# A change to a kernel

A Trainium2 kernel in raw Bass. Each change is traced through the code before it is run; then its result is given, and at the end why.

## The inputs

From the reference program:

~~~python
D_MODEL = 1024
BATCH = 1
SEQ = 512
DEPTH = 1
MLA_HEADS = 8
MLA_NOPE = 64
MLA_ROPE = 32
MLA_V = 64
MLA_QK = MLA_NOPE + MLA_ROPE
MLA_Q_RANK = 384
MLA_KV_RANK = 256
ROPE_THETA = 10000.0
NSA_HEADS = 8
NSA_KV_HEADS = 2
NSA_GROUP = NSA_HEADS // NSA_KV_HEADS
NSA_HEAD_DIM = 64
N_BRANCH = 3
CMP_BLOCK = 32
CMP_STRIDE = 16
CMP_HIDDEN = 128
SEL_BLOCK = 64
SEL_TOP_N = 16
WINDOW = 512
FORCE_SCORE = 1e4
REL_BUCKETS = 32
REL_MAX_DIST = 128
D_FF = 4 * D_MODEL
Q_BLOCK = 128
SEL_Q_BLOCK = 64
EPS = 1e-6
MLA_OUT = MLA_HEADS * MLA_V
NSA_OUT = NSA_HEADS * NSA_HEAD_DIM
MIX_WIDTH = MLA_OUT + NSA_OUT
IN_SPLIT_SIZES = (MLA_Q_RANK, MLA_KV_RANK, MLA_ROPE, NSA_HEADS * NSA_HEAD_DIM,
                  2 * N_BRANCH * NSA_KV_HEADS * NSA_HEAD_DIM, N_BRANCH * NSA_HEADS)
D_IN = sum(IN_SPLIT_SIZES)
kernel_name = "hymba_mla_nsa_hybrid_block"
_drawn_inputs = setup_inputs
def setup_inputs(seed: int = 0) -> dict:
    key = jax.random.key(seed)
    ks = jax.random.split(key, 21)
    L = DEPTH
    def nrm(k, shape, scale):
        return jax.random.normal(k, shape, jnp.float32) * scale
    def gain(k, shape):
        return 1.0 + 0.01 * jax.random.normal(k, shape, jnp.float32)
    return {
        "x": nrm(ks[0], (BATCH, SEQ, D_MODEL), 1.0),
        "ln1_g": gain(ks[1], (L, D_MODEL)),
        "w_in": nrm(ks[2], (L, D_MODEL, D_IN), D_MODEL ** -0.5),
        "mla_cq_norm_g": gain(ks[3], (L, MLA_Q_RANK)),
        "mla_ckv_norm_g": gain(ks[4], (L, MLA_KV_RANK)),
        "mla_w_uq": nrm(ks[5], (L, MLA_Q_RANK, MLA_HEADS * MLA_QK), MLA_Q_RANK ** -0.5),
        "mla_w_ukv": nrm(ks[6], (L, MLA_KV_RANK, MLA_HEADS * (MLA_NOPE + MLA_V)), MLA_KV_RANK ** -0.5),
        "mla_q_gain": gain(ks[7], (L, MLA_QK)),
        "mla_k_gain": gain(ks[8], (L, MLA_QK)),
        "nsa_q_gain": gain(ks[9], (L, NSA_HEAD_DIM)),
        "nsa_k_gain": gain(ks[10], (L, N_BRANCH, NSA_HEAD_DIM)),
        "nsa_cmp_pe": nrm(ks[11], (L, 2, CMP_BLOCK, NSA_HEAD_DIM), 0.1),
        "nsa_cmp_w1": nrm(ks[12], (L, 2, CMP_BLOCK * NSA_HEAD_DIM, CMP_HIDDEN), (CMP_BLOCK * NSA_HEAD_DIM) ** -0.5),
        "nsa_cmp_w2": nrm(ks[13], (L, 2, CMP_HIDDEN, NSA_HEAD_DIM), CMP_HIDDEN ** -0.5),
        "rel_bias": nrm(ks[14], (REL_BUCKETS, NSA_HEADS), 0.5),
        "grp_norm_mla": gain(ks[15], (L, MLA_OUT)),
        "grp_norm_nsa": gain(ks[16], (L, NSA_OUT)),
        "w_o": nrm(ks[17], (L, MIX_WIDTH, D_MODEL), MIX_WIDTH ** -0.5),
        "ln2_g": gain(ks[18], (L, D_MODEL)),
        "w_up": nrm(ks[19], (L, D_MODEL, D_FF), D_MODEL ** -0.5),
        "w_down": nrm(ks[20], (L, D_FF, D_MODEL), D_FF ** -0.5),
    }
def setup_inputs(seed=0):
    import zlib
    import numpy as np
    out = dict(_drawn_inputs(seed))
    spreads = {}
    factors = {'ln1_g': 4.749,
     'mla_cq_norm_g': 8.0,
     'mla_ckv_norm_g': 7.623,
     'mla_q_gain': 8.0,
     'mla_k_gain': 8.0,
     'nsa_q_gain': 8.0,
     'nsa_k_gain': 8.0,
     'grp_norm_mla': 8.0,
     'grp_norm_nsa': 8.0,
     'ln2_g': 7.643}
    for name, (base, spread) in spreads.items():
        noise = np.random.default_rng([zlib.crc32(name.encode()), seed]).standard_normal(out[name].shape)
        drawn = base * np.exp(spread * noise) if base else spread * noise
        out[name] = __import__('jax').numpy.asarray(drawn.astype(out[name].dtype))
    for name, factor in factors.items():
        out[name] = (out[name] * factor).astype(out[name].dtype)
    return out
~~~

## The kernel

This version passes the check below. Parts that the changes do not touch are left out, as marked.

~~~python
from contextlib import ExitStack
import concourse.bass as bass
import numpy as np
from concourse import mybir
F32 = mybir.dt.float32
F32R = mybir.dt.float32r
ALU = mybir.AluOpType
ACT = mybir.ActivationFunctionType
AX = mybir.AxisListType
P = 128
D_MODEL, SEQ, D_FF = 1024, 512, 4096
NT = SEQ // P
KD = D_MODEL // P
HEADS = 8
NOPE, ROPE, QK, VD = 64, 32, 96, 64
Q_RANK, KV_RANK = 384, 256
HD = 64
CMP_BLOCK, CMP_STRIDE, CMP_HIDDEN = 32, 16, 128
N_CMP = SEQ // CMP_STRIDE - 1
NC = 32
# ... lines 21 to 36 left out
    def add(what, count, width, split=True):
# ... lines 38 to 52 left out
PIECES = weight_pieces()
PIECE_AT = {(what, i): n for n, (what, i, _, _) in enumerate(PIECES)}
SPLIT_AT = {n: m for m, n in enumerate(n for n, p in enumerate(PIECES) if p[3])}
SPLITS = list(SPLIT_AT)
RAW, RING = 3, 5
# ... lines 58 to 60 left out
VEC = NEAR + FAR
class Signal:
    def __init__(self, nc, ctx, name, known, step=1):
        self.sem = ctx.enter_context(nc.semaphore(name))
        self.name, self.known, self.step, self.count = name, known, step, 0
    def mark(self, key=0):
        self.count += self.step
        self.known[self.name, key] = self.count
        return self.sem, self.step
    def at(self, key=0):
        return self.sem, self.known.get((self.name, key), self.step)
# ... lines 72 to 81 stand in the diff
DENSE += [("nq", t) for t in range(NT)] + [("nkv", t) for t in range(NT)] + [("cmp", t) for t in range(NT)]
DENSE += [("wo", c, t) for c in range(2) for t in range(NT)]
# ... lines 84 to 97 left out
SPLIT_AFTER, SPLIT_AT_UNIT = {}, {}
_early = (("cq", NT - 1), ("ckv", NT - 1), ("uq", NT - 1, 1), ("ukv", NT - 1, 1), ("wo", 0, NT - 1))
for _m, _n in enumerate(SPLITS[RING:]):
# ... lines 101 to 109 stand in the diff
        SPLIT_AFTER.setdefault(_g, []).append(_n)
def out_of(n):
    return OUTS.index(UNITS[n][0:2])
CONST_AT, _at = {}, 0
for _name, _n in (("ident", P), ("mask", SEQ), ("rope", NT * 64), ("g_q", QK), ("g_k", QK), ("g_nq", HD), ("g_nk", 3 * HD),
# ... lines 115 to 120 left out
def build(nc, a, out, known):
    with ExitStack() as ctx:
        base = (nc.sbuf_base + 63) // 64 * 64
        top = [base]
        def place(name, cols, dt=F32, at=None, parts=P):
            off = top[0] if at is None else at
            if at is None:
                top[0] += cols * 4
            assert off + cols * 4 <= nc.sbuf_usable_end, (name, off)
            return nc.alloc_sbuf_tensor_at(name, [parts, cols], dt, offset=off)[:, :]
        def psum(name):
            return ctx.enter_context(nc.psum_tensor(name, [P, 512], F32))[:, :]
        def signal(name, step=1):
            return Signal(nc, ctx, name, known, step)
        x = place("x", NT * D_MODEL).rearrange("p (t d) -> p t d", t=NT)
        raw = place("raw", RAW * 1024).rearrange("p (s n) -> p s n", s=RAW)
        w_hi = place("w_hi", RING * 1024, F32R).rearrange("p (s n) -> p s n", s=RING)
        w_lo = place("w_lo", RING * 1024, F32R).rearrange("p (s n) -> p s n", s=RING)
        act_hi = place("act_hi", KD * SEQ, F32R).rearrange("p (k s) -> p k s", k=KD)
# ... lines 140 to 149 left out
        bias_c = place("bias_c", NT * 2 * P).rearrange("p (t g n) -> p t g n", t=NT, g=2)
        r_work = top[0]
        s_buf = place("s_buf", 2 * 512).rearrange("p (b n) -> p b n", b=2)
# ... lines 153 to 159 stand in the diff
        consts = place("consts", CONST_COLS)
        kr = place("kr", NT * ROPE).rearrange("p (t n) -> p t n", t=NT)
        gates = place("gates", NT * 24).rearrange("p (t n) -> p t n", t=NT)
# ... lines 163 to 180 left out
        taps = place("taps", 4 * SEQ, at=r_mk).rearrange("p (j s) -> p j s", j=4)
        bias_ct = place("bias_ct", 2 * SEQ, at=r_mk + 8192).rearrange("p (g s) -> p g s", g=2)
        v_diag = place("v_diag", 2 * 256, at=r_mk + 12288).rearrange("p (g n) -> p g n", g=2)
        hid_v = place("hid_v", 2 * P, at=r_mk + 14336).rearrange("p (g h c) -> p g h c", g=2, h=4)
        k_cmp = place("k_cmp", NC, at=r_mk + 15360)
        hid_k = place("hid_k", 2 * NC, at=r_mk + 15488)
        kc_row = place("kc_row", HD, at=r_mk + 15744, parts=64)
        kc_sq = place("kc_sq", HD, at=r_mk + 16000, parts=64)
# ... lines 189 to 192 left out
        gate_t = place("gate_t", SEQ, at=r_mla + 13824, parts=24)
        z_buf = place("z_buf", 3 * 2 * 2 * N_CMP, at=r_mla + 12288).rearrange("p (a b n) -> p a b n", a=3, b=2)
# ... lines 195 to 198 left out
        def const(name, parts=P):
            at, n = CONST_AT[name]
            return consts[0:parts, at:at + n]
# ... lines 202 to 204 left out
        def stat(n):
            stat_at[0] += n
            assert stat_at[0] <= 384
            return stats[:, stat_at[0] - n:stat_at[0]]
        ss_ln, rs_ln = stat(NT), stat(NT)
# ... lines 210 to 216 stand in the diff
        banks = [psum(f"bank{i}") for i in range(8)]
        D, T, S, O = banks[0:2], banks[2:4], banks[4:6], banks[6:8]
        TD = T + D
        x_in = [signal(f"x_in{t}", 16) for t in range(NT)]
        raw_in = [signal(f"raw_in{s}", 16) for s in range(RAW)]
        consts_in, gain1_in, gainc_in = signal("consts_in", 16), signal("gain1_in", 16), signal("gainc_in", 16)
        onehot_in, vec_out = signal("onehot_in", 16), signal("vec_out", 16)
        bias_in, biasc_in = signal("bias_in", 16), signal("biasc_in", 16)
        gaing_in, gain2_in, y_out = signal("gaing_in", 16), signal("gain2_in", 16), signal("y_out", 16)
        hi_done, lo_done = signal("hi_done"), signal("lo_done")
        piece_used, taps_used = signal("piece_used"), signal("taps_used")
        dense_done, turned = signal("dense_done"), signal("turned")
        scores, half_scored, mixed = signal("scores"), signal("half_scored"), signal("mixed")
        squares, copied, turn_hi = signal("squares"), signal("copied"), signal("turn_hi")
        probs, relu_done, a_hi_done = signal("probs"), signal("relu_done"), signal("a_hi_done")
        act_pt, exp_small = signal("act_pt"), signal("exp_small")
        summed, scaled, turn_lo = signal("summed"), signal("scaled"), signal("turn_lo")
        lows, dve_pt, o_used = signal("lows"), signal("dve_pt"), signal("o_used")
        dve_step, x2_done, sq_done, a_lo_done = signal("dve_step"), signal("x2_done"), signal("sq_done"), signal("a_lo_done")
        y_done = signal("y_done")
        rsqrt_done, pool_step, roped = signal("rsqrt_done"), signal("pool_step"), signal("roped")
        vec_dram = nc.dram_tensor("bias_by_distance", [HEADS, VEC], F32, kind="Internal").ap()
        def bank_of(kind, key):
            return known.get(("bank", kind, key), 0)
# ... lines 241 to 245 left out
        def used_by(n):
# ... lines 247 to 254 left out
            return dense_done.at(last_user(n))
        def up_bank(half, f):
            return ((S + O) if half == 0 else (D + T))[f % 4]
        def down_banks(half, c):
# ... lines 259 to 265 stand in the diff
            for t in range(NT):
                sp.dma_start(x[:, t, :], a["x"][t * P:(t + 1) * P, :]).then_inc(*x_in[t].mark())
            for n, (what, i, width, split) in enumerate(PIECES):
                if n >= RAW:
                    sp.wait_ge(*raw_free(n - RAW))
                sp.dma_start(raw[:, n % RAW, 0:width], a["weights"][n, :, 0:width]).then_inc(*raw_in[n % RAW].mark(n))
# ... lines 272 to 361 left out
        def _(act):
# ... lines 363 to 371 left out
            def after(group):
                for n in SPLIT_AFTER.get(group, ()):
                    split_hi(n)
            def to_hi(key, dst, cols, width):
                act.wait_ge(*turned.at(key))
                src = TD[bank_of("T", key)][:, 0:cols * width].rearrange("p (k s) -> p k s", k=cols)
                if key[0] == "mix":
                    src = backwards(src)
                act.activation(dst, src, ACT.Copy).then_inc(*turn_hi.mark(key))
# ... lines 381 to 451 left out
            def exp_unit(n):
                kind, t, h = UNITS[n]
                nk = 2 * P if kind == "cmp" else (t + 1) * P
                act.wait_ge(*lows.at(n))
                if n >= 2:
                    act.wait_ge(*turned.at(("p", n - 2)))
# ... lines 458 to 464 stand in the diff
                kind, t, h = UNITS[n]
                nk = 2 * P if kind == "cmp" else (t + 1) * P
                act.wait_ge(*turned.at(("p", n)))
                if n >= 2:
                    act.wait_ge(*mixed.at(n - 2))
                act.activation(pt_buf[:, n % 2, 0:nk], TD[bank_of("T", ("p", n))][:, 0:nk], ACT.Copy).then_inc(*act_pt.mark(n))
            def row_in(key):
                b, t = key
# ... lines 473 to 478 stand in the diff
                two = (b, t - 2) if t >= 2 else ("nq", NT - 2 + t) if b == "nkv" else None
                if two:
                    act.wait_ge(*scaled.at(two))
                if b == "nq":
                    act.activation(square, bank, ACT.Square).then_inc(*squares.mark(key))
                    act.activation(raw_row[:, j, :], bank, ACT.Copy).then_inc(*copied.mark(key))
                else:
                    src = bank.rearrange("p (b v n) -> p b v n", b=2, v=2)
                    two_b = lambda r: r[:, 0:256].rearrange("p (b n) -> p b n", b=2)
# ... lines 488 to 494 stand in the diff
                if n - 1 >= 0 and n - 1 < last:
# ... lines 496 to 509 stand in the diff
                if i >= 0:
                    act.wait_ge(*squares.at(("mix", i // NT, i % NT)))
                act.activation(square, src, ACT.Square, accum_out=ss_mix[:, g * NT + t:g * NT + t + 1]).then_inc(*squares.mark(("mix", g, t)))
            for n in range(N_MLA, N_MLA + 3):
                if (n - 3) % 2 == 0:
                    pt_out(n - 3)
# ... lines 516 to 549 stand in the diff
                    act.wait_ge(*o_used.at(("cmp", t)))
                    mix_square(1, t)
                done = n - 10
                if done >= N_MLA and UNITS[done][0] == "cmp":
# ... lines 554 to 587 left out
        def _(dve):
# ... lines 589 to 593 left out
            def after(group):
                for n in SPLIT_AFTER.get(group, ()):
                    split_lo(n)
# ... lines 597 to 626 left out
                dve.tensor_copy(bias_vec[:, lo:hi], TD[bank_of("T", ("vec", j))][0:8, 0:hi - lo]).then_inc(*dve_step.mark(f"vec{j}"))
# ... lines 628 to 697 left out
            def pt_out(n):
                kind, t, h = UNITS[n]
                nk = 2 * P if kind == "cmp" else (t + 1) * P
                dve.wait_ge(*turned.at(("p", n)))
                if n >= 2:
                    dve.wait_ge(*mixed.at(n - 2))
                dve.tensor_copy(pt_buf[:, n % 2, 0:nk], TD[bank_of("T", ("p", n))][:, 0:nk]).then_inc(*dve_pt.mark(n))
# ... lines 705 to 711 stand in the diff
                    dve.wait_ge(*dve_step.at(("den", t)))
                dve.tensor_scalar(d, d, 1e-30, None, ALU.max).then_inc(*dve_step.mark(("d1", kind, t)))
                dve.wait_ge(*dve_step.at(("d1", kind, t)))
                dve.reciprocal(r, d).then_inc(*dve_step.mark(("d2", kind, t)))
# ... lines 716 to 733 left out
            def nsa_sum(key):
                b, t = key
                n = 8 if b == "nq" else 4
                dve.wait_ge(*squares.at(key))
                dve.tensor_reduce(ss_row[:, 8 * (t % 2):8 * (t % 2) + n], square[:, 0:n * HD].rearrange("p (h n) -> p h n", h=n),
                                  AX.X, ALU.add).then_inc(*summed.mark(key))
            def nsa_row(key):
# ... lines 741 to 757 left out
                else:
                    gain = const("g_nk")[:, HD:3 * HD].rearrange("p (b n) -> p b n", b=2).unsqueeze(2).to_broadcast([P, 2, 2, HD])
                    dve.tensor_tensor(fin[:, 0:256].rearrange("p (b g n) -> p b g n", b=2, g=2), row.rearrange("p (b g) n -> p b g n", b=2),
                                      gain, ALU.mult).then_inc(*scaled.mark(key))
            def nsa_turned(key):
                b, t = key
                k = 4 if b == "nq" else 2
                dve.wait_ge(*turned.at(key))
# ... lines 766 to 771 stand in the diff
                    pt_out(n - 3)
# ... lines 773 to 823 stand in the diff
                    i = g * NT + t - 2
                    if i >= 0:
                        dve.wait_ge(*turned.at(("mix", i // NT, i % NT)))
                src = o_mla[:, t, :] if g == 0 else o_nsa[:, t % 2, :]
                dve.scalar_tensor_tensor(mix_row[:, (g * NT + t) % 2, :], src, rs_mix[:, g * NT + t:g * NT + t + 1],
                                         gain_grp[:, 512 * g:512 * g + 512], ALU.mult, ALU.mult).then_inc(*dve_step.mark(("mixrow", g, t)))
# ... lines 830 to 896 stand in the diff
                done = n - 5
                if done >= N_MLA and done < last:
                    kind, t, h = UNITS[done]
                    if kind == "cmp" or h == HEADS - 1:
# ... lines 901 to 915 left out
                    dve.tensor_tensor(xs, D[bank_of("D", key)], xs, ALU.add).then_inc(*x2_done.mark((c, t)))
# ... lines 917 to 944 left out
        def _(pe):
            bank_users = {"D": [], "T": []}
            def take(kind, key, freed_by):
                users = bank_users[kind]
                if len(users) >= 2:
                    sig, k = users[-2]
                    pe.wait_ge(*sig.at(k))
                known["bank", kind, key] = len(users) % 2
                users.append((sig_key := freed_by))
                return (D if kind == "D" else T)[(len(users) - 1) % 2]
# ... lines 955 to 967 left out
            def turn(key, tiles, freed_by, kind="T", step=P):
                bank = take(kind, key, freed_by)
                if kind == "D":
                    known["bank", "T", key] = 2 + known["bank", "D", key]
                for i, tile in enumerate(tiles):
                    k, m = tile.shape
                    ins = pe.transpose(bank[0:m, i * step:i * step + k], tile, ident[0:k, 0:k])
                ins.then_inc(*turned.mark(key))
# ... lines 976 to 980 left out
            def project(block_, t, pieces=range(4)):
                n = BLOCK_COLS[block_]
                key = (block_, t)
                if pieces[0] == 0:
                    take("D", key, (copied, key))
                dst = D[known["bank", "D", key]][:, 0:n]
                if block_ == "cq":
                    pe.wait_ge(*turn_lo.at(("ln1", t, 1)))
                for i in pieces:
                    h, l = piece(block_, i)
                    for j in range(2):
                        k = 2 * i + j
                        ins = three(dst, (act_hi[:, k, t * P:(t + 1) * P], act_lo[:, k, t * P:(t + 1) * P]), n,
                                    (h[:, j * n:(j + 1) * n], l[:, j * n:(j + 1) * n]), k == 0, k == KD - 1)
                    if i < 3 and t == NT - 1:
                        used(ins, block_, i)
                if pieces[-1] == 3:
                    ins.then_inc(*dense_done.mark(key))
# ... lines 999 to 1067 left out
            def mix_unit(n):
# ... lines 1069 to 1075 left out
                if kind == "cmp":
                    for g in range(2):
                        ins = pe.matmul(bank[:, 256 * g:256 * g + 256], pt_buf[:, n % 2, g * P:(g + 1) * P], v_diag[:, g, :], start=True, stop=True)
                else:
                    for j in range(t + 1):
                        v = m_v[:, j, h * VD:(h + 1) * VD] if kind == "mla" else \
                            n_v[:, j, int(kind == "win"), HD * (h // 4):HD * (h // 4) + HD]
                        ins = pe.matmul(bank[:, 64 * h:64 * h + 64], pt_buf[:, n % 2, j * P:(j + 1) * P], v, start=j == 0, stop=j == t)
                ins.then_inc(*mixed.mark(n))
            def turn_nsa(key):
                b, t = key
                pe.wait_ge(*scaled.at(key))
                turn(key, [o_nsa[:, t % 2, k * P:(k + 1) * P] for k in range(4 if b == "nq" else 2)], (dve_step, ("turned", key)))
            for half in range(2):
                pe.wait_ge(*copied.at(("turned", ("ukv", NT - 1, half))))
# ... lines 1091 to 1161 stand in the diff
                    mix_unit(n - 4)
                if n - 9 >= N_MLA and n - 9 < last and UNITS[n - 9][0] == "cmp":
                    turn_mix(1, UNITS[n - 9][1])
            for c in range(2):
                for t in range(NT):
# ... lines 1167 to 1170 left out
                    for i in range(4):
                        h, l = piece("wo", 4 * c + i)
                        for j in range(2):
                            k = 2 * i + j
                            ins = three(dst, (act_hi[:, k, t * P:(t + 1) * P], act_lo[:, k, t * P:(t + 1) * P]), 512,
# ... lines 1176 to 1237 left out
    return np.eye(P, dtype=np.float32), mask, rope.reshape(P, -1), onehot
# ... lines 1239 to 1265 left out
    w2 = v["nsa_cmp_w2"][0].transpose(1, 0, 2).reshape(P, -1)
# ... lines 1267 to 1275 left out
    known = {}
    for _ in range(2):
        nc = bacc.Bacc("TRN2", target_bir_lowering=False, num_devices=1)
        ins = {k: nc.dram_tensor(k, x.shape, mybir.dt.from_np(x.dtype), kind="ExternalInput").ap() for k, x in arrays.items()}
# ... lines 1280 to 1283 left out
~~~

## The check

Each version is built for the chip and then run in the instruction-level simulator with its race detector on. The run must end, and the outputs must be finite and agree with the reference within bounds. A version can fail by a data race, a semaphore race, a deadlock, NaN or inf, wrong values, a read of memory that it has not written, or a refusal by the build. The simulator fills memory that was never written with NaN and refuses most reads of bytes that still belong to an earlier tile.

## Change 1, to the kernel above

~~~diff
--- before.py
+++ after.py
@@ -72,10 +72,13 @@
 UNITS = [("mla", t, h) for t in range(NT) for h in range(HEADS)]
 N_MLA = len(UNITS)
 for _t in range(NT):
-    UNITS += [("sel", _t, h) for h in range(HEADS)]
-    UNITS += [("win", _t, h) for h in range(HEADS)]
-    UNITS += [("cmp", _t, 0)]
-OUTS = [("mla", t) for t in range(NT)] + [(b, t) for t in range(NT) for b in ("sel", "win", "cmp")]
+    UNITS += [(b, _t, h) for b in ("sel", "win") for h in range(HEADS)]
+    UNITS += {0: [], 1: [("cmp", 0, 0), ("cmp", 1, 0)]}.get(_t, [("cmp", _t, 0)])
+OUTS = list(dict.fromkeys(u[0:2] for u in UNITS))
+ROWS = [(b, t) for b in ("nq", "nkv", "cmp") for t in range(NT)]
+def unit_of(row, piece_):
+    return 2 * (4 * row + piece_) // 3
+ROW_END = [unit_of(r, 3) for r in range(len(ROWS))]
 DENSE = [("cq", t) for t in range(NT)] + [("ckv", t) for t in range(NT)]
 DENSE += [("uq", t, c) for t in range(NT) for c in range(2)]
 DENSE += [("ukv", t, c) for t in range(NT) for c in range(2)]
@@ -101,9 +104,9 @@
     _g = last_user(SPLITS[_m])
     _what = PIECES[_n][0]
     if _what == "wo" and PIECES[_n][1] < RING:
-        SPLIT_AT_UNIT.setdefault(N_MLA + 5 + 3 * PIECES[_n][1], []).append(_n)
+        SPLIT_AT_UNIT.setdefault(N_MLA + 20 + 3 * PIECES[_n][1], []).append(_n)
     elif _g in (("nq", NT - 1), ("nkv", NT - 1)):
-        SPLIT_AT_UNIT.setdefault(4 * (3 if _g[0] == "nq" else 7) + 1 + PIECES[SPLITS[_m]][1], []).append(_n)
+        SPLIT_AT_UNIT.setdefault(1 + unit_of(ROWS.index(_g), PIECES[SPLITS[_m]][1]), []).append(_n)
     elif _g in _early:
         SPLIT_AFTER.setdefault(DENSE[DENSE.index(_g) - 1], []).append(_n)
     else:
@@ -153,7 +156,9 @@
         p_buf = place("p_buf", 2 * 512).rearrange("p (b n) -> p b n", b=2)
         pt_buf = place("pt_buf", 2 * 512).rearrange("p (b n) -> p b n", b=2)
         r_temp = top[0]
-        raw_row = place("raw_row", 2 * 512).rearrange("p (b n) -> p b n", b=2)
+        raw_all = place("raw_row", 2 * 512)
+        raw_row = raw_all.rearrange("p (b n) -> p b n", b=2)
+        raw_cmp = raw_all.rearrange("p (t n) -> p t n", t=NT)
         square = place("square", 512)
         r_onsa = top[0]
         o_nsa = place("o_nsa", 2 * 512).rearrange("p (b n) -> p b n", b=2)
@@ -210,7 +215,7 @@
         ss_c, rs_c, ss_kr = stat(2 * NT), stat(2 * NT), stat(NT)
         ss_row, rs_row = stat(16), stat(16)
         neg_max = stat(8 * 2)
-        den, rden = stat(8 * 3), stat(8 * 3)
+        den, rden = stat(8 * 4), stat(8 * 4)
         half_neg = stat(8)
         ss_mix, rs_mix = stat(2 * NT), stat(2 * NT)
         pe_col, kc_ss, kc_rs = stat(2), stat(1), stat(1)
@@ -259,7 +264,6 @@
             return (D + T) if (half + c) % 2 == 0 else (S + O)
         def backwards(tiles):
             return tiles[:, :, ::-1]
-        nsa_rows = [(b, t) for b in ("nq", "nkv") for t in range(NT)]
         block = ctx.enter_context(nc.Block())
         @block.sync
         def _(sp):
@@ -458,7 +462,7 @@
                 if kind == "cmp":
                     act.activation(p_buf[:, n % 2, 0:nk], s_buf[:, n % 2, 0:nk], ACT.Exp, scale=-1.0).then_inc(*probs.mark(n))
                 else:
-                    m, d = (h + 8 * out_of(n)) % 16, h + 8 * (out_of(n) % 3)
+                    m, d = (h + 8 * out_of(n)) % 16, h + 8 * (out_of(n) % 4)
                     act.activation(p_buf[:, n % 2, 0:nk], s_buf[:, n % 2, 0:nk], ACT.Exp, scale=-1.0,
                                    bias=neg_max[:, m:m + 1], accum_out=den[:, d:d + 1]).then_inc(*probs.mark(n))
             def pt_out(n):
@@ -473,6 +477,11 @@
                 act.wait_ge(*dense_done.at(key))
                 bank = D[bank_of("D", key)]
                 j = t % 2
+                if b == "cmp":
+                    act.wait_ge(*scaled.at(("nkv", NT - 2 + t // 2)))
+                    act.activation(raw_cmp[:, t, :], bank[:, 0:256], ACT.Copy).then_inc(*copied.mark(("raw", t)))
+                    act.activation(gates[:, t, :], bank[:, 256:280], ACT.Exp, scale=-1.0).then_inc(*copied.mark(key))
+                    return
                 before = (b, t - 1) if t else ("nq", NT - 1) if b == "nkv" else None
                 if before:
                     act.wait_ge(*summed.at(before))
@@ -488,7 +497,6 @@
                     act.activation(two_b(square), src[:, :, 0, :], ACT.Square).then_inc(*squares.mark(key))
                     act.activation(n_v[:, t, :, :], src[:, :, 1, :], ACT.Copy).then_inc(*copied.mark(("nv", t)))
                     act.activation(two_b(raw_row[:, j, :]), src[:, :, 0, :], ACT.Copy).then_inc(*copied.mark(key))
-                after(key)
             def unit_step(n, last):
                 if n - 3 >= 0 and (n - 3) % 2 == 0:
                     pt_out(n - 3)
@@ -496,14 +504,16 @@
                     exp_unit(n - 1)
             for n in range(N_MLA):
                 unit_step(n, N_MLA)
-                if n % 4 == 0 and n:
-                    row_in(nsa_rows[n // 4 - 1])
+                if n - 1 in ROW_END:
+                    row_in(ROWS[ROW_END.index(n - 1)])
                 for m in SPLIT_AT_UNIT.get(n, ()):
                     split_hi(m)
             def top_taps(t):
                 act.wait_ge(*turned.at(("taps", t)))
-                act.activation(taps[0:HD, :, t * P:(t + 1) * P],
-                               TD[bank_of("T", ("taps", t))][0:HD, :].rearrange("p (j s) -> p j s", j=4), ACT.Copy).then_inc(*copied.mark(("taps", t)))
+                bank = TD[bank_of("T", ("taps", t))][:, 0:2 * P].rearrange("p (j s) -> p j s", j=2)
+                for i in range(2):
+                    act.activation(taps[0:HD, i:4:2, t * P:(t + 1) * P], bank[HD * i:HD * i + HD, :, :],
+                                   ACT.Copy).then_inc(*copied.mark(("taps", t, i)))
             def mix_square(g, t):
                 src = o_mla[:, t, :] if g == 0 else o_nsa[:, t % 2, :]
                 i = g * NT + t - 1
@@ -516,34 +526,25 @@
                 if n - 1 < N_MLA:
                     exp_unit(n - 1)
                 if n == N_MLA:
-                    row_in(nsa_rows[-1])
-            for t in range(NT):
-                key = ("cmp", t)
-                act.wait_ge(*dense_done.at(key))
-                bank = D[bank_of("D", key)]
-                if t >= 2:
-                    act.wait_ge(*turned.at(("taps", t - 2)))
-                src = bank[:, 0:256].rearrange("p (j n) -> p j n", j=4).unsqueeze(2).to_broadcast([P, 4, 2, HD])
-                act.activation(raw_row[:, t % 2, :].rearrange("p (j d n) -> p j d n", j=4, d=2), src, ACT.Copy).then_inc(*copied.mark(("dup", t)))
-                act.activation(gates[:, t, :], bank[:, 256:280], ACT.Exp, scale=-1.0).then_inc(*copied.mark(key))
-                after(key)
-                if t:
-                    top_taps(t - 1)
-            top_taps(NT - 1)
-            for t in range(NT):
-                act.wait_ge(*o_used.at(("mla", t)))
-                mix_square(0, t)
-            for kv in range(2):
-                act.wait_ge(*dve_step.at(("z", kv)))
-                act.activation(z_buf[:, 1, kv, :], z_buf[:, 0, kv, :], ACT.Exp, scale=-1.0).then_inc(*exp_small.mark(kv))
-            for t in range(NT):
-                to_hi(("mix", 0, t), act_hi[:, 0:4, t * P:(t + 1) * P], 4, P)
+                    row_in(ROWS[-1])
             last = len(UNITS)
             for n in range(N_MLA, last + 3):
                 if n - 3 >= N_MLA and (n - 3) % 2 == 0:
                     pt_out(n - 3)
                 if n - 1 >= N_MLA and n - 1 < last:
                     exp_unit(n - 1)
+                u = n - N_MLA
+                if 1 <= u < 1 + NT:
+                    top_taps(u - 1)
+                if 6 <= u < 6 + NT:
+                    act.wait_ge(*o_used.at(("mla", u - 6)))
+                    mix_square(0, u - 6)
+                if u in (14, 18):
+                    kv = (u - 14) // 4
+                    act.wait_ge(*dve_step.at(("z", kv)))
+                    act.activation(z_buf[:, 1, kv, :], z_buf[:, 0, kv, :], ACT.Exp, scale=-1.0).then_inc(*exp_small.mark(kv))
+                if 20 <= u < 20 + NT:
+                    to_hi(("mix", 0, u - 20), act_hi[:, 0:4, (u - 20) * P:(u - 19) * P], 4, P)
                 done = n - 5
                 if done >= N_MLA and (done < last) and UNITS[done][0] == "cmp" and UNITS[done][1] < NT - 1:
                     t = UNITS[done][1]
@@ -705,7 +706,7 @@
             def out_row(kind, t):
                 m = OUTS.index((kind, t))
                 bank = O[m % 2].rearrange("p (h n) -> p h n", h=HEADS)
-                d, r = den[:, 8 * (m % 3):8 * (m % 3) + 8], rden[:, 8 * (m % 3):8 * (m % 3) + 8]
+                d, r = den[:, 8 * (m % 4):8 * (m % 4) + 8], rden[:, 8 * (m % 4):8 * (m % 4) + 8]
                 n = max(i for i, u in enumerate(UNITS) if u[0] == kind and u[1] == t)
                 dve.wait_ge(*probs.at(n))
                 if kind == "cmp":
@@ -766,6 +767,12 @@
                 dst = (n_q if b == "nq" else n_k)[:, :, t * P:(t + 1) * P]
                 src = TD[bank_of("T", key)][:, 0:k * P].rearrange("p (k s) -> p k s", k=k)
                 dve.tensor_copy(dst, backwards(src) if b == "nq" else src).then_inc(*dve_step.mark(("turned", key)))
+            def gate_row(t):
+                dve.wait_ge(*copied.at(("cmp", t)))
+                g = gates[:, t, :]
+                dve.tensor_scalar(g, g, 1.0, None, ALU.add).then_inc(*dve_step.mark(("g0", t)))
+                dve.wait_ge(*dve_step.at(("g0", t)))
+                dve.reciprocal(g, g).then_inc(*dve_step.mark(("g1", t)))
             dve.wait_ge(*pool_step.at("gnq"))
             for n in range(N_MLA):
                 if n - 3 >= 0 and (n - 3) % 2 == 1:
@@ -773,51 +780,30 @@
                 low_unit(n)
                 if n % 8 == 5 and n >= 8:
                     out_row("mla", n // 8 - 1)
-                if n % 4 == 0 and n:
-                    nsa_sum(nsa_rows[n // 4 - 1])
-                    after(nsa_rows[n // 4 - 1])
-                if n % 4 == 2 and n >= 4:
-                    nsa_row(nsa_rows[n // 4 - 1])
-                if n % 4 == 0 and n >= 8:
-                    nsa_turned(nsa_rows[n // 4 - 2])
+                if n - 1 in ROW_END:
+                    r = ROW_END.index(n - 1)
+                    if ROWS[r][0] == "cmp":
+                        gate_row(ROWS[r][1])
+                    else:
+                        nsa_sum(ROWS[r])
+                if n - 3 in ROW_END[0:8]:
+                    nsa_row(ROWS[ROW_END.index(n - 3)])
+                if n - 5 in ROW_END[0:8]:
+                    nsa_turned(ROWS[ROW_END.index(n - 5)])
                 for m in SPLIT_AT_UNIT.get(n, ()):
                     split_lo(m)
             for n in range(N_MLA, N_MLA + 3):
                 if (n - 3) % 2 == 1:
                     pt_out(n - 3)
-                if n == N_MLA:
-                    nsa_turned(nsa_rows[-2])
-                    nsa_sum(nsa_rows[-1])
-                    after(nsa_rows[-1])
+            gate_row(NT - 1)
+            out_row("mla", NT - 1)
             def low_taps(t):
-                dve.wait_ge(*copied.at(("taps", t)))
-                src = TD[bank_of("T", ("taps", t))][HD:P, :].rearrange("p (j s) -> p j s", j=4)
+                bank = TD[bank_of("T", ("taps", t))][:, 0:2 * P].rearrange("p (j s) -> p j s", j=2)
                 lo = int(t == 0)
-                dve.tensor_copy(taps[HD:P, :, t * P - 1 + lo:(t + 1) * P - 1], src[:, :, lo:]).then_inc(*dve_step.mark(("taps", t)))
-            nsa_row(nsa_rows[-1])
-            out_row("mla", NT - 1)
-            nsa_turned(nsa_rows[-1])
-            dve.memset(v_diag, 0.0).then_inc(*dve_step.mark("vd0"))
-            dve.memset(hid_v, 0.0).then_inc(*dve_step.mark("hv0"))
-            dve.memset(hid_k, 0.0).then_inc(*dve_step.mark("hk0"))
-            for t in range(NT):
-                dve.wait_ge(*copied.at(("cmp", t)))
-                g = gates[:, t, :]
-                dve.tensor_scalar(g, g, 1.0, None, ALU.add).then_inc(*dve_step.mark(("g0", t)))
-                dve.wait_ge(*dve_step.at(("g0", t)))
-                dve.reciprocal(g, g).then_inc(*dve_step.mark(("g1", t)))
-                after(("cmp", t))
-                if t:
-                    low_taps(t - 1)
-            low_taps(NT - 1)
-            for g in range(2):
-                dve.wait_ge(*turned.at(("bc", g)))
-                dve.tensor_copy(bias_c[:, :, g, :], TD[bank_of("T", ("bc", g))].rearrange("p (t n) -> p t n", t=NT)).then_inc(*dve_step.mark(("bc", g)))
-            dve.wait_ge(*turned.at("gt"))
-            dve.tensor_copy(gate_t.rearrange("p (t s) -> p t s", t=NT),
-                            backwards(TD[bank_of("T", "gt")][0:24, :].rearrange("p (t s) -> p t s", t=NT))).then_inc(*dve_step.mark("gt"))
-            dve.wait_ge(*turned.at("gates"))
-            dve.tensor_copy(gates, TD[bank_of("T", "gates")][:, 0:NT * 24].rearrange("p (t n) -> p t n", t=NT)).then_inc(*dve_step.mark("gates"))
+                for i in range(2):
+                    dve.wait_ge(*copied.at(("taps", t, i)))
+                    dve.tensor_copy(taps[HD:P, i:4:2, t * P - 1 + lo:(t + 1) * P - 1],
+                                    bank[HD * i:HD * i + HD, :, lo:]).then_inc(*dve_step.mark(("taps", t, i)))
             def mix_rows(g, t):
                 dve.wait_ge(*rsqrt_done.at(("mix", g, t)))
                 if g or t:
@@ -830,67 +816,86 @@
             def mix_lows(g, t):
                 at = (slice(None), slice(4 * g, 4 * g + 4), slice(t * P, (t + 1) * P))
                 to_lo(("mix", g, t), act_lo[at], act_hi[at], 4)
-            for kv in range(2):
-                dve.wait_ge(*turned.at(("hid", kv)))
-                bank = TD[bank_of("T", ("hid", kv))]
-                dve.tensor_copy(pe_col[:, kv:kv + 1], bank[:, 64:65]).then_inc(*dve_step.mark(("pe", kv)))
-                dve.wait_ge(*dve_step.at(("pe", kv)))
-                dve.tensor_scalar(z_buf[:, 0, kv, :], bank[:, 0:2 * N_CMP], pe_col[:, kv:kv + 1], None, ALU.add).then_inc(*dve_step.mark(("z", kv)))
-            dve.wait_ge(*gaing_in.at())
-            mix_rows(0, 0)
-            mix_rows(0, 1)
-            for kv in range(2):
-                dve.wait_ge(*exp_small.at(kv))
-                e = z_buf[:, 1, kv, :]
-                dve.tensor_scalar(e, e, 1.0, None, ALU.add).then_inc(*dve_step.mark(("e1", kv)))
-                dve.wait_ge(*dve_step.at(("e1", kv)))
-                dve.reciprocal(z_buf[:, 2, kv, :], e).then_inc(*dve_step.mark(("e2", kv)))
-                dve.wait_ge(*dve_step.at(("e2", kv)))
-                dve.wait_ge(*dve_step.at(("z", kv)))
-                z = z_buf[:, 0, kv, :].rearrange("p (g c) -> p g c", g=2)
-                r = z_buf[:, 2, kv, :].rearrange("p (g c) -> p g c", g=2)
-                if kv == 0:
-                    dve.wait_ge(*dve_step.at("hk0"))
-                    dve.tensor_tensor(hid_k.rearrange("p (g c) -> p g c", g=2)[:, :, 0:N_CMP], z, r, ALU.mult).then_inc(*dve_step.mark("hid_k"))
-                else:
-                    for g in range(2):
-                        rep = lambda v: v[:, g, :].unsqueeze(1).to_broadcast([P, 4, N_CMP])
-                        dve.tensor_tensor(hid_v[:, g, :, 0:N_CMP], rep(z), rep(r), ALU.mult).then_inc(*dve_step.mark(("hid_v", g)))
-            for t in range(2):
-                mix_lows(0, t)
-                mix_rows(0, t + 2)
-            dve.wait_ge(*turned.at("kc"))
-            bank = TD[bank_of("T", "kc")]
-            dve.tensor_copy(kc_row, bank[0:64, 0:HD]).then_inc(*dve_step.mark("kc0"))
-            dve.wait_ge(*dve_step.at("kc0"))
-            dve.tensor_tensor(kc_sq, kc_row, kc_row, ALU.mult).then_inc(*dve_step.mark("kc1"))
-            dve.wait_ge(*dve_step.at("kc1"))
-            dve.tensor_reduce(kc_ss[0:64, :], kc_sq, AX.X, ALU.add).then_inc(*dve_step.mark("kc_ss"))
-            dve.wait_ge(*turned.at("vc"))
-            bank = TD[bank_of("T", "vc")]
-            for h in range(4):
-                ps = slice(32 * h, 32 * h + 32)
-                dve.tensor_copy(v_diag[ps, :, HD * h:HD * h + HD], bank[ps, 0:2 * HD].rearrange("p (g n) -> p g n", g=2)).then_inc(*dve_step.mark(("vd", h)))
-            dve.wait_ge(*rsqrt_done.at("kc"))
-            dve.scalar_tensor_tensor(kc_sq, kc_row, kc_rs[0:64, :], const("g_nk", 64)[:, 0:HD], ALU.mult, ALU.mult).then_inc(*dve_step.mark("kc2"))
-            for t in range(2, NT):
-                mix_lows(0, t)
-            dve.wait_ge(*turned.at("kcT"))
-            bank = TD[bank_of("T", "kcT")]
-            dve.tensor_copy(k_cmp[0:64, :], bank[0:64, 0:NC]).then_inc(*dve_step.mark("k0"))
-            dve.tensor_copy(k_cmp[64:128, :], bank[0:64, NC:2 * NC]).then_inc(*dve_step.mark("k_cmp"))
+            def compress(u):
+                if 2 <= u < 2 + NT:
+                    low_taps(u - 2)
+                if u == 5:
+                    dve.wait_ge(*turned.at("gt"))
+                    dve.tensor_copy(gate_t.rearrange("p (t s) -> p t s", t=NT),
+                                    backwards(TD[bank_of("T", "gt")][0:24, :].rearrange("p (t s) -> p t s", t=NT))).then_inc(*dve_step.mark("gt"))
+                if u == 7:
+                    dve.wait_ge(*turned.at("gates"))
+                    dve.tensor_copy(gates, TD[bank_of("T", "gates")][:, 0:NT * 24].rearrange("p (t n) -> p t n", t=NT)).then_inc(*dve_step.mark("gates"))
+                    dve.memset(v_diag, 0.0).then_inc(*dve_step.mark("vd0"))
+                    dve.memset(hid_v, 0.0).then_inc(*dve_step.mark("hv0"))
+                    dve.memset(hid_k, 0.0).then_inc(*dve_step.mark("hk0"))
+                if u in (8, 9):
+                    g = u - 8
+                    dve.wait_ge(*turned.at(("bc", g)))
+                    dve.tensor_copy(bias_c[:, :, g, :], TD[bank_of("T", ("bc", g))].rearrange("p (t n) -> p t n", t=NT)).then_inc(*dve_step.mark(("bc", g)))
+                if u in (13, 17):
+                    kv = (u - 13) // 4
+                    dve.wait_ge(*turned.at(("hid", kv)))
+                    bank = TD[bank_of("T", ("hid", kv))]
+                    dve.tensor_copy(pe_col[:, kv:kv + 1], bank[:, 64:65]).then_inc(*dve_step.mark(("pe", kv)))
+                    dve.wait_ge(*dve_step.at(("pe", kv)))
+                    dve.tensor_scalar(z_buf[:, 0, kv, :], bank[:, 0:2 * N_CMP], pe_col[:, kv:kv + 1], None, ALU.add).then_inc(*dve_step.mark(("z", kv)))
+                if u in (16, 20):
+                    kv = (u - 16) // 4
+                    dve.wait_ge(*exp_small.at(kv))
+                    e = z_buf[:, 1, kv, :]
+                    dve.tensor_scalar(e, e, 1.0, None, ALU.add).then_inc(*dve_step.mark(("e1", kv)))
+                    dve.wait_ge(*dve_step.at(("e1", kv)))
+                    dve.reciprocal(z_buf[:, 2, kv, :], e).then_inc(*dve_step.mark(("e2", kv)))
+                    dve.wait_ge(*dve_step.at(("e2", kv)))
+                    z = z_buf[:, 0, kv, :].rearrange("p (g c) -> p g c", g=2)
+                    r = z_buf[:, 2, kv, :].rearrange("p (g c) -> p g c", g=2)
+                    if kv == 0:
+                        dve.tensor_tensor(hid_k.rearrange("p (g c) -> p g c", g=2)[:, :, 0:N_CMP], z, r, ALU.mult).then_inc(*dve_step.mark("hid_k"))
+                    else:
+                        for g in range(2):
+                            rep = lambda v: v[:, g, :].unsqueeze(1).to_broadcast([P, 4, N_CMP])
+                            dve.tensor_tensor(hid_v[:, g, :, 0:N_CMP], rep(z), rep(r), ALU.mult).then_inc(*dve_step.mark(("hid_v", g)))
+                if u == 18:
+                    dve.wait_ge(*gaing_in.at())
+                if 18 <= u < 18 + NT:
+                    mix_rows(0, u - 18)
+                if 21 <= u < 21 + NT:
+                    mix_lows(0, u - 21)
+                if u == 22:
+                    dve.wait_ge(*turned.at("kc"))
+                    bank = TD[bank_of("T", "kc")]
+                    dve.tensor_copy(kc_row, bank[0:64, 0:HD]).then_inc(*dve_step.mark("kc0"))
+                    dve.wait_ge(*dve_step.at("kc0"))
+                    dve.tensor_tensor(kc_sq, kc_row, kc_row, ALU.mult).then_inc(*dve_step.mark("kc1"))
+                    dve.wait_ge(*dve_step.at("kc1"))
+                    dve.tensor_reduce(kc_ss[0:64, :], kc_sq, AX.X, ALU.add).then_inc(*dve_step.mark("kc_ss"))
+                if u == 23:
+                    dve.wait_ge(*turned.at("vc"))
+                    bank = TD[bank_of("T", "vc")]
+                    for h in range(4):
+                        ps = slice(32 * h, 32 * h + 32)
+                        dve.tensor_copy(v_diag[ps, :, HD * h:HD * h + HD], bank[ps, 0:2 * HD].rearrange("p (g n) -> p g n", g=2)).then_inc(*dve_step.mark(("vd", h)))
+                if u == 25:
+                    dve.wait_ge(*rsqrt_done.at("kc"))
+                    dve.scalar_tensor_tensor(kc_sq, kc_row, kc_rs[0:64, :], const("g_nk", 64)[:, 0:HD], ALU.mult, ALU.mult).then_inc(*dve_step.mark("kc2"))
+                if u == 27:
+                    dve.wait_ge(*turned.at("kcT"))
+                    bank = TD[bank_of("T", "kcT")]
+                    dve.tensor_copy(k_cmp[0:64, :], bank[0:64, 0:NC]).then_inc(*dve_step.mark("k0"))
+                    dve.tensor_copy(k_cmp[64:128, :], bank[0:64, NC:2 * NC]).then_inc(*dve_step.mark("k_cmp"))
             last = len(UNITS)
-            dve.wait_ge(*dve_step.at("gates"))
             dve.wait_ge(*bias_in.at())
             for n in range(N_MLA, last + 5):
                 if n - 3 >= N_MLA and n - 3 < last and (n - 3) % 2 == 1:
                     pt_out(n - 3)
                 if n < last:
                     low_unit(n)
+                compress(n - N_MLA)
                 if n - 1 >= N_MLA and n - 1 < last and UNITS[n - 1][0] == "cmp":
                     t, m = UNITS[n - 1][1], out_of(n - 1)
                     dve.wait_ge(*probs.at(n - 1))
-                    dve.tensor_reduce(den[:, 8 * (m % 3):8 * (m % 3) + 8], p_buf[:, (n - 1) % 2, 0:256].rearrange("p (h c) -> p h c", h=HEADS),
+                    dve.tensor_reduce(den[:, 8 * (m % 4):8 * (m % 4) + 8], p_buf[:, (n - 1) % 2, 0:256].rearrange("p (h c) -> p h c", h=HEADS),
                                       AX.X, ALU.add).then_inc(*dve_step.mark(("den", t)))
                 for m in SPLIT_AT_UNIT.get(n, ()):
                     split_lo(m)
@@ -1091,71 +1096,83 @@
             for n in range(N_MLA + 4):
                 if n < N_MLA:
                     score_unit(n)
-                    project(*nsa_rows[n // 4], [n % 4])
+                    for r, key in enumerate(ROWS):
+                        here = [i for i in range(4) if unit_of(r, i) == n]
+                        if here:
+                            project(*key, here)
                 if n - 2 >= 0 and n - 2 < N_MLA:
                     turn_unit(n - 2)
                 if n - 4 >= 0:
                     mix_unit(n - 4)
-                if n < N_MLA and n % 4 == 3 and n >= 4:
-                    turn_nsa(nsa_rows[n // 4 - 1])
+                if n - 4 in ROW_END[0:8]:
+                    turn_nsa(ROWS[ROW_END.index(n - 4)])
             def turn_taps(t):
-                pe.wait_ge(*copied.at(("dup", t)))
-                turn(("taps", t), [raw_row[:, t % 2, j * P:(j + 1) * P] for j in range(4)], (dve_step, ("taps", t)))
-            for t in range(NT):
-                project("cmp", t)
-                if t == 0:
-                    turn_nsa(nsa_rows[-1])
-                if t:
-                    turn_taps(t - 1)
-            turn_taps(NT - 1)
-            for g in range(2):
-                pe.wait_ge(*biasc_in.at(HEADS - 1))
-                turn(("bc", g), [bias_ct[:, g, t * P:(t + 1) * P] for t in reversed(range(NT))], (dve_step, ("bc", g)))
-            pe.wait_ge(*dve_step.at(("g1", NT - 1)))
-            turn("gt", [gates[:, t, :] for t in range(NT)], (dve_step, "gt"))
-            pe.wait_ge(*dve_step.at("gt"))
-            turn("gates", [gate_t[:, t * P:(t + 1) * P] for t in range(NT)], (dve_step, "gates"), step=24)
-            for t in range(NT):
-                pe.wait_ge(*dve_step.at(("taps", t)))
-            for kv in range(2):
-                bank = take("T", ("hid", kv), (dve_step, ("z", kv)))
-                for part in range(2):
-                    for lp in range(16):
-                        n = PIECE_AT["w1", 2 * kv + lp // 8]
-                        if part == 0 and lp % 8 == 0:
-                            pe.wait_ge(*raw_in[n % RAW].at(n))
-                        w = raw[:, n % RAW, (lp % 8) * P:(lp % 8 + 1) * P]
-                        if part == 0:
-                            tok = taps[:, 2 * kv:2 * kv + 2, 2 * lp:2 * lp + CMP_STRIDE * (N_CMP - 1) + 1:CMP_STRIDE]
-                            ins = pe.matmul(bank[:, 0:2 * N_CMP], w, tok, start=lp == 0, stop=lp == 15)
-                        else:
-                            ins = pe.matmul(bank[:, 64:65], w, const("pe")[:, 16 * kv + lp:16 * kv + lp + 1], start=lp == 0, stop=lp == 15)
-                            if lp == 7:
-                                ins.then_inc(*taps_used.mark(n))
-                ins.then_inc(*turned.mark(("hid", kv)))
+                turn(("taps", t), [raw_cmp[:, t, j * P:(j + 1) * P] for j in range(2)], (dve_step, ("taps", t, 1)))
+            def hidden(kv, quarter):
+                if quarter == 0:
+                    take("D", ("hid", kv), (dve_step, ("z", kv)))
+                    known["bank", "T", ("hid", kv)] = 2 + known["bank", "D", ("hid", kv)]
+                bank = TD[known["bank", "T", ("hid", kv)]]
+                n = PIECE_AT["w1", 2 * kv + quarter % 2]
+                pe.wait_ge(*raw_in[n % RAW].at(n))
+                for i in range(8):
+                    lp = 8 * (quarter % 2) + i
+                    w = raw[:, n % RAW, i * P:(i + 1) * P]
+                    if quarter < 2:
+                        tok = taps[:, 2 * kv:2 * kv + 2, 2 * lp:2 * lp + CMP_STRIDE * (N_CMP - 1) + 1:CMP_STRIDE]
+                        ins = pe.matmul(bank[:, 0:2 * N_CMP], w, tok, start=lp == 0, stop=lp == 15)
+                    else:
+                        ins = pe.matmul(bank[:, 64:65], w, const("pe")[:, 16 * kv + lp:16 * kv + lp + 1], start=lp == 0, stop=lp == 15)
+                if quarter == 2:
+                    ins.then_inc(*taps_used.mark(n))
+                if quarter == 3:
+                    ins.then_inc(*turned.mark(("hid", kv)))
             def turn_mix(g, t):
                 pe.wait_ge(*dve_step.at(("mixrow", g, t)))
                 turn(("mix", g, t), [mix_row[:, (g * NT + t) % 2, k * P:(k + 1) * P] for k in range(4)],
                      (turn_lo, ("mix", g, t)), kind="D")
-            turn_mix(0, 0)
-            turn_mix(0, 1)
-            pe.wait_ge(*dve_step.at("hid_k"))
-            bank = take("T", "kc", (dve_step, "kc0"))
-            pe.matmul(bank[0:64, 0:HD], hid_k, const("w2")[:, 0:HD], start=True, stop=True).then_inc(*turned.mark("kc"))
-            bank = take("T", "vc", (dve_step, ("vd", 3)))
-            for g in range(2):
-                pe.wait_ge(*dve_step.at(("hid_v", g)))
-                ins = pe.matmul(bank[:, g * HD:(g + 1) * HD], hid_v[:, g, :, :].rearrange("p h c -> p (h c)"), const("w2")[:, HD:], start=True, stop=True)
-            ins.then_inc(*turned.mark("vc"))
-            for t in range(2, NT):
-                turn_mix(0, t)
-            pe.wait_ge(*dve_step.at("kc2"))
-            turn("kcT", [kc_sq], (dve_step, "k_cmp"))
+            def compress(u):
+                if u == 0:
+                    pe.wait_ge(*copied.at(("cmp", NT - 1)))
+                if u < NT:
+                    turn_taps(u)
+                if u == 4:
+                    pe.wait_ge(*dve_step.at(("g1", NT - 1)))
+                    turn("gt", [gates[:, t, :] for t in range(NT)], (dve_step, "gt"))
+                if u == 6:
+                    pe.wait_ge(*dve_step.at("gt"))
+                    turn("gates", [gate_t[:, t * P:(t + 1) * P] for t in range(NT)], (dve_step, "gates"), step=24)
+                if u in (7, 8):
+                    g = u - 7
+                    pe.wait_ge(*biasc_in.at(HEADS - 1))
+                    turn(("bc", g), [bias_ct[:, g, t * P:(t + 1) * P] for t in reversed(range(NT))], (dve_step, ("bc", g)))
+                if u == 9:
+                    pe.wait_ge(*dve_step.at(("taps", NT - 1, 1)))
+                if 9 <= u < 17:
+                    hidden((u - 9) // 4, (u - 9) % 4)
+                if u == 21:
+                    pe.wait_ge(*dve_step.at("hid_k"))
+                    bank = take("T", "kc", (dve_step, "kc0"))
+                    pe.matmul(bank[0:64, 0:HD], hid_k, const("w2")[:, 0:HD], start=True, stop=True).then_inc(*turned.mark("kc"))
+                if u == 22:
+                    pe.wait_ge(*dve_step.at(("hid_v", 1)))
+                    bank = take("T", "vc", (dve_step, ("vd", 3)))
+                    for g in range(2):
+                        ins = pe.matmul(bank[:, g * HD:(g + 1) * HD], hid_v[:, g, :, :].rearrange("p h c -> p (h c)"), const("w2")[:, HD:], start=True, stop=True)
+                    ins.then_inc(*turned.mark("vc"))
+                if 19 <= u < 19 + NT:
+                    turn_mix(0, u - 19)
+                if u == 26:
+                    pe.wait_ge(*dve_step.at("kc2"))
+                    turn("kcT", [kc_sq], (dve_step, "k_cmp"))
             last = len(UNITS)
-            pe.wait_ge(*dve_step.at("k_cmp"))
+            pe.wait_ge(*dve_step.at(("turned", ROWS[7])))
             for n in range(N_MLA, last + 10):
                 if n < last:
+                    if UNITS[n] == ("cmp", 0, 0):
+                        pe.wait_ge(*dve_step.at("k_cmp"))
                     score_unit(n)
+                compress(n - N_MLA)
                 if n - 2 >= N_MLA and n - 2 < last:
                     turn_unit(n - 2)
                 if n - 4 >= N_MLA and n - 4 < last:
~~~

### Trace

1. Hunks in order.
- UNITS, OUTS: cmp of tile 0 moves behind win of tile 1, giving 68 NSA units. ROWS has 12 rows; `unit_of` spreads 48 pieces over 32 units.
- SPLIT_AT_UNIT: wo splits at +20; nq and nkv splits follow `unit_of`.
- raw_cmp: a four-way view of raw_row. den, rden: four slots of 8 columns.
- ACT: cmp branch in `row_in`; `top_taps` reads two partition halves; mix_square, z exp and to_hi move into the NSA loop.
- DVE: `gate_row`, new `low_taps`, `compress(u)` inside the NSA loop.
- PE: cmp projections in the MLA loop; two-tile `turn_taps`; hidden layer in D, taps, gt, gates, bc, kc, vc, kcT in T, all inside the NSA loop by `compress(u)`.

2. Row schedule. `unit_of(r,3)` gives ROW_END = 2, 4, 7, 10, 12, 15, 18, 20, 23, 26, 28, 31. ACT takes row r at n = end+1 (3, 5, 8, ... 29) and the last one at n == N_MLA. DVE sums at end+1, scales at end+3, and copies the transpose at end+5; PE transposes at end+4. For row 0: PE projects by n=2, DVE sums at 3 and scales at 5, PE turns at 6, DVE copies at 7. For row 7: 20, 21, 23, 24, 25. Everything lies inside 32 units, and the last loop of DVE also runs `gate_row(NT - 1)` itself. No row is dropped.

3. Does raw_cmp overwrite a live raw_row? raw_cmp 0 and 1 cover raw_row 0, and 2 and 3 cover raw_row 1. The last readers of those halves are nkv 2 and nkv 3. `act.wait_ge(*scaled.at(("nkv", NT - 2 + t // 2)))` names nkv 2 for t = 0, 1 and nkv 3 for t = 2, 3. PE reads raw_cmp only after `copied.at(("cmp", NT - 1))`, ACT's last row mark. Ordered.

4. Are the taps indices right? The cmp block is k g0, k g1, v g0, v g1, 64 columns each. Tile j holds kv j, with group i on partitions 64i to 64i+63. The destination `i:4:2` is i and i+2, which is 2*kv+g, what `taps[:, 2 * kv:2 * kv + 2, ...]` reads. For t=0 the lower half starts at column 0 with source column 1; both sides have 127 columns. ACT may read partitions 64–127 while DVE reads 0–63 of one bank; the Trainium skill's PSUM page allows two engines on different quadrants of one bank.

5. Is m_k still read when taps overlay it? Taps are written after `turned(("taps", t))`, a PE increment behind every MLA score matmul; the TensorE page says matmuls complete in program order. This holds.

6. Next is the two-bank rotation. `take` says: `if len(users) >= 2: sig, k = users[-2]; pe.wait_ge(*sig.at(k))`. Each T user therefore waits for the reader of the user two places back. Before, the taps ran outside the unit pipeline. Now PE's step n is `score_unit(n)`, `compress(n - N_MLA)`, `turn_unit(n - 2)`, `mix_unit(n - 4)`. With u = n − 32, and the p transposes in T (the default kind of `turn`), the T users are:
- u=0: taps0. u=1: taps1 (no turn_unit, since n − 2 is below N_MLA).
- u=2: taps2, p of NSA unit 0.
- u=3: taps3, p of unit 1. u=4: gt, p of unit 2.

7. Run it. u=0: taps0 waits for unit p 30, whose pt_out is in the tail loops. u=1: taps1 waits for p 31, also in the tails. u=2: score_unit(34) is issued; taps2 waits for `("taps", 0, 1)`. DVE writes that mark in `compress(2)` via `if 2 <= u < 2 + NT: low_taps(u - 2)`, after its low_unit(34), which has its scores. ACT's top_taps(0) is at its u=1. This one is met.

8. Still at PE u=2: `turn_unit(n - 2)` takes T. Now users[-2] is taps1, freed by `(dve_step, ("taps", 1, 1))`. DVE marks that in low_taps(1), at its u=3. The DVE loop at n=35 runs `low_unit(n)` before `compress(n - N_MLA)`. low_unit(35) produces `lows` for unit 35, on which exp_unit waits, so it must have unit 35's scores. Those come from PE's score_unit(35), at u=3, after the transpose that is blocked at u=2. Is that a cycle? PE u=2 → DVE low_taps(1) → DVE low_unit(35) → PE score_unit(35) → PE u=2. It closes.

9. The bodies of turn_unit and low_unit are left out, so could the transposes sit elsewhere? Both pt_out functions read `TD[bank_of("T", ("p", n))]`, so p lies in T or D. If all p were in D, the D users near u=9 would be p of 6, hid0, p of 7, p of 8; the last waits for `("z", 0)`, which DVE marks at u=13 behind low_unit(45), while PE stands at u=10. That is a cycle too. With p alternating by parity, either unit 0 meets step 8, or unit 1 in T, behind taps2 and taps3, waits at u=3 for low_taps(2) of DVE's u=4. Each arrangement stops. For low_unit, only scores of its own unit can feed `lows.at(n)`, and PE has no earlier score_unit(35).

10. Is there another instance? With p in T, taps3 at u=3 has users taps2, p0 before it and waits for taps2, marked by DVE at u=4 behind score_unit(36), which PE issues at u=4. gt at u=4 waits for taps3, marked at DVE u=5. The schedule fits only without the p transposes between. Later entries are spaced well: kc at u=21 is freed by kc0 at DVE u=22 and met by vc at PE u=22, whose score is already issued.

11. den in four slots: sel0, win0, sel1, win1, cmp0, cmp1 are m = 4 to 9, slots 0, 1, 2, 3, 0, 1. Slot 0's out_row for sel0 is at u=12, before cmp0's sums at u=33. No clash. The D users hid0, hid1, mix00, mix01, mix02 also resolve: mix02 at PE u=21 waits for DVE's mix_lows(0,0) at u=21, whose score is issued.

12. Weighing: the indices, overlays and row timing hold. The T rotation does not: PE should stop in NSA step 2 before the transpose of its first NSA unit, with DVE stuck at low_unit(35) and ACT behind it. This depends on no timing, as every queue is in order. No race or wrong value is expected to be seen first. The forecast is a deadlock.

Verdict before the run: it deadlocks (chance of passing: 6 in 100).

### Result

The version deadlocked.

~~~text
DeadlockException: Deadlock detected!
simulate(): machine quiescent with 27 timeline(s) still parked — deadlock:
  core 0 I-1068: parked on SemWait { wait: SyncWait { sync_type: semaphore, id: 122, ant_name: Some("turned"), wait_mode: sem_ge_imm, wait_value: Some(80), wait_reg: None }, receive_overhead_ns: 4 }
  core 0 I-167: parked on SemWait { wait: SyncWait { sync_type: semaphore, id: 120, ant_name: Some("taps_used"), wait_mode: sem_ge_imm, wait_value: Some(1), wait_reg: None }, receive_overhead_ns: 0 }
  core 0 I-2297: parked on SemWait { wait: SyncWait { sync_type: semaphore, id: 123, ant_name: Some("scores"), wait_mode: sem_ge_imm, wait_value: Some(36), wait_reg: None }, receive_overhead_ns: 11 }
  core 0 I-4572: parked on SemWait { wait: SyncWait { sync_type: semaphore, id: 140, ant_name: Some("dve_step"), wait_mode: sem_ge_imm, wait_value: Some(48), wait_reg: None }, receive_overhead_ns: 29 }
  core 0 I-534: parked on SemWait { wait: SyncWait { sync_type: semaphore, id: 126, ant_name: Some("squares"), wait_mode: sem_ge_imm, wait_value: Some(41), wait_reg: None }, receive_overhead_ns: 35 }
[cut]
~~~

## Trying a fix

Step 8 found it. Scores 36 is score_unit(35), which DVE's low_unit(35) lacks; dve_step 48 is likely PE's wait for ("taps", 1, 1), and turned 80 likely ACT's for ("p", 32). The repair can take the taps transposes out of the T rotation; D is idle between cmp rows and hidden.

~~~diff
--- before.py
+++ after.py
@@ -1108,5 +1108,5 @@
                     turn_nsa(ROWS[ROW_END.index(n - 4)])
             def turn_taps(t):
-                turn(("taps", t), [raw_cmp[:, t, j * P:(j + 1) * P] for j in range(2)], (dve_step, ("taps", t, 1)))
+                turn(("taps", t), [raw_cmp[:, t, j * P:(j + 1) * P] for j in range(2)], (dve_step, ("taps", t, 1)), kind="D")
             def hidden(kv, quarter):
                 if quarter == 0:
~~~

In D, taps2 waits for DVE's u=2 and taps3 for u=3, each after its score was issued; hid0 and hid1 wait for taps2 and taps3. Every reader uses TD, so the bank follows. In T, gt, gates, bc, kc, vc and kcT then fit between the p transposes. The left-out waits of Pool, SP and out_row that stand behind the stop, and the paired cmp units 64 and 65, were never reached and may hide a second fault. Chance of passing: 72 in 100.

The patched version passed the check.

The pass confirms that moving the taps turns to D is enough, and step 10's two further instances go with them. It does not prove `turn_unit`, left out, nor was the patched version run on a chip. The patch cures the fault and takes no part of the change back. In exchange, taps 0 and 1 now wait for the copies of cmp rows 2 and 3, which `compress(0)` awaits anyway. No other printed place needs mending.

## Why change 1 failed

The deciding rule is in `take`: each user of a two-bank kind waits for the reader of `users[-2]`. That reader may not stand, in its own queue, behind work that the blocked engine issues only later. In DVE's loop `low_unit(n)` stands before `compress(n - N_MLA)`.

The kernel before the change turned the taps in T before the NSA unit loop, and DVE ran every `low_taps` before its first NSA `low_unit`, so no reader of the taps stood behind an NSA score.

A chip would hang too: the waits are circular, and the Trainium skill's page on debugging hangs names unsatisfiable dependencies as a usual cause.

The trace in hindsight. The forecast was right. Step 8 decided it, and the parked scores wait bears out its `low_unit(35)`.

Two details of step 2 are false. `gate_row(NT - 1)` stands after DVE's tail loop `for n in range(N_MLA, N_MLA + 3)`, not in a loop. Not everything lies inside the 32 units either: ACT's `row_in(ROWS[-1])` at `n == N_MLA` and that `gate_row` come after them. The row is still handled, so its conclusion stands.

Steps 8 and 9 rest on the left-out `turn_unit` and `low_unit`. The scores wait settles the second; the pass with only the taps moved fits unit transposes in T. Step 3 leans on the left-out part of `nsa_row`, and steps 4 and 5 on the column packing and on what lies at `r_mk`; the patched version's pass supports them without proving them.

Step 10's further instances are absent from the patched version: taps 3 is in D, and gt, still in T, finds the p of unit 0 two places back instead of taps 3.

To carry over. When transposes are moved into a software-pipelined loop that shares a two-bank rotation, list the bank's users in the new issue order and check that each tenant's reader does not stand behind work that the blocked engine issues only in a later trip.
